# A change to a kernel

A Trainium2 kernel in raw Bass. Each change is traced through the code before it is run; then its result is given, and at the end why.

## The inputs

From the reference program:

~~~python
D_MODEL = 1024
BATCH = 1
SEQ = 512
DEPTH = 2
CHUNK = 64
N_EVEN = (DEPTH + 1) // 2
N_ODD = DEPTH // 2
LRU_WIDTH = 512
LRU_BLOCKS = 8
LRU_BLOCK = LRU_WIDTH // LRU_BLOCKS
LRU_CONV = 4
LRU_C = 8.0
SB_HEADS = 8
SB_HEAD_DIM = 64
SB_WIDTH = SB_HEADS * SB_HEAD_DIM
SB_QBLOCK = 128
EVEN_IN = 2 * LRU_WIDTH + 3 * SB_WIDTH
EVEN_MIX = LRU_WIDTH + SB_WIDTH
SW_HEADS = 16
SW_KV_HEADS = 4
SW_GROUPS = SW_HEADS // SW_KV_HEADS
SW_HEAD_DIM = 64
SW_WINDOW = 128
SW_WINDOW_CHUNKS = SW_WINDOW // CHUNK
ODD_IN = (SW_HEADS + 2 * SW_KV_HEADS) * SW_HEAD_DIM
ROPE_THETA = 10000.0
D_FF = 2816
FFN_CONV = 3
RMS_EPS = 1e-6
kernel_name = "hybrid_rglru_stickbreak_swa_convffn"
~~~

The reference program's inputs, by name, type and shape:

~~~text
x: float32 [1, 512, 1024]
positions: int32 [1, 512]
even_w_in: float32 [1, 1024, 2560]
even_conv_w: float32 [1, 4, 512]
even_conv_b: float32 [1, 512]
lru_w_a: float32 [1, 8, 64, 64]
lru_b_a: float32 [1, 8, 64]
lru_w_x: float32 [1, 8, 64, 64]
lru_b_x: float32 [1, 8, 64]
lru_lambda: float32 [1, 512]
even_w_out: float32 [1, 1024, 1024]
odd_w_qkv: float32 [1, 1024, 1536]
odd_sinks: float32 [1, 16]
odd_w_o: float32 [1, 1024, 1024]
ffn_w_up: float32 [2, 1024, 5632]
ffn_conv_w: float32 [2, 3, 5632]
ffn_conv_b: float32 [2, 5632]
ffn_w_down: float32 [2, 2816, 1024]
norm_mix_pre: float32 [2, 1024]
norm_mix_post: float32 [2, 1024]
norm_ffn_pre: float32 [2, 1024]
norm_ffn_post: float32 [2, 1024]
~~~

## The kernel

This version passes the check below. Parts that the changes do not touch are left out, as marked.

~~~python
from contextlib import ExitStack
import numpy as np
import concourse.bass as bass
from concourse import mybir
F32 = mybir.dt.float32
F32R = mybir.dt.float32r
BF16 = mybir.dt.bfloat16
I32 = mybir.dt.int32
ALU = mybir.AluOpType
ACT = mybir.ActivationFunctionType
AX = mybir.AxisListType
P = 128
T = 512
# ... lines 14 to 18 left out
HD = 64
# ... lines 20 to 22 left out
CHUNK = 64
NCH = T // CHUNK
KV = 4
EPS = 1e-6
SCALE = HD ** -0.5
MASKED = -1e30
RING = 3
UK = 8
DOWN_K = [(0, 8), (8, 16), (16, FT)]
N_IN, N_OUT, N_UP, N_DOWN, N_QKV = 10, 4, FT, 4 * len(DOWN_K), 6
U_IN = 0
U_OUT = [N_IN, 0]
U_UP = [U_OUT[0] + N_OUT, 0]
U_DOWN = [U_UP[0] + N_UP, 0]
U_QKV = U_DOWN[0] + N_DOWN
U_OUT[1] = U_QKV + N_QKV
U_UP[1] = U_OUT[1] + N_OUT
# ... lines 40 to 48 left out
def group_of(u):
    shift = 0
    for layer in range(2):
        if u >= U_DOWN[layer] + N_DOWN:
            shift += G_SHIFT
        elif u >= U_DOWN[layer]:
            return U_DOWN[layer] - shift + (u - U_DOWN[layer]) // len(DOWN_K)
    return u - shift
# ... lines 57 to 59 left out
ROPE_UNITS = [U_QKV + j for j in (0, 1, 3, 4, 5)]
U_LAST_OUT = U_OUT[1] + 3
OWN_SLOT = U_UP + [U_LAST_OUT]
SW_STEPS = 2 * KV
HALVED = {U_UP[0], U_UP[0] + 1, U_QKV, U_QKV + 1, U_UP[1], U_UP[1] + 1}
# ... lines 65 to 77 left out
    for layer in range(2):
# ... lines 79 to 89 left out
def build(nc, io, out):
    es = ExitStack()
    def sem(name):
        return es.enter_context(nc.semaphore(name))
# ... lines 94 to 133 left out
    cos_t = place("cos_t", [P, T], F32)
    sin_t = place("sin_t", [P, T], F32)
# ... lines 136 to 150 left out
    def inbig(name, shape, dt):
        t = at(name, shape, dt, big.at_)
        big.at_ += size(shape, dt)
        assert big.at_ <= where[0], name
        return t
    SPAN = sum(T - P * j for j in range(TT))
    OFF = [0, T, 2 * T, T + (T - P)]
# ... lines 158 to 182 left out
    for layer in range(2):
        x_at = big0 + (1 + layer) * DT * T * 4
        w_lo.append(at(f"w_lo_x{layer}", [P, UK, 2, P], F32R, x_at))
        w_raw.append(at(f"w_raw_x{layer}", [P, UK, 2, P], F32, x_at))
        w_hi.append(at(f"w_hi_x{layer}", [P, UK, 2, P], F32R, x_at + DT * T * 4))
    for slots, t in ((w_lo, hx_lo), (w_raw, hx_lo_f32)):
        slots.append(t[:, :, HALF:T].rearrange("p k (b n) -> p k b n", b=2))
    big.at_ = big0
    y_hi = inbig("y_hi", [P, DT, T], F32R)
    y_lo = inbig("y_lo", [P, DT, T], F32R)
    mix0 = big.at_
    big.at_ = mix0
    qr = inbig("qr", [P, KV, NCH, 2, CHUNK], F32)
    kk = at("kk", [P, KV, T], F32, tmp0)
    assert tmp0 + KV * T * 4 <= big0
    v1 = inbig("v1", [P, TT, KV * HD], F32)
    v1s = inbig("v1s", [P, TT, KV * HD], F32)
    rp, rsw = [], []
# ... lines 201 to 208 stand in the diff
    x_tok = at("x_tok", [P, TT, D], F32, m_at + TT * D * 4)
    last_gain = at("last_gain", [P, D], F32, tables_at)
    ps = es.enter_context(nc.psum_tensor("ps", [P, 8 * T], F32))
    def bank(b, n=1):
        return ps[:, T * b:T * (b + n)]
    OUT0_BANKS = [6, 0, 4, 2]
    def tokens_of(h):
        return slice(HALF * h, HALF * h + HALF)
    def halves(t):
        return t.rearrange("p (h c) -> p h c", h=2)
    def out_tile(u, b0, b):
        if u in HALVED:
            return bank(b0, 2).rearrange("p (h b c) -> p b h c", h=2, b=2)[:, b]
        return halves(bank(b0 + b))
    def group_banks(g):
        if g == G_QKV + N_QKV - 1:
            return 0
        if g >= G_OUT1:
            return (2, 0, 4)[(g - N_IN) % 3]
        if N_IN <= g < N_IN + N_OUT:
            return OUT0_BANKS[g - N_IN]
        return 2 * (g % 3) if g < N_IN else 2 * ((g - N_IN) % 3)
    def out_half_bank(u, h):
        return bank((6, 3)[h] if u == U_LAST_OUT else group_banks(group_of(u)) + h)
    S_BANKS, T_BANK, O_BANK = 4, 6, 7
# ... lines 234 to 237 left out
    const_in, vec_in, pos_in, gates_in, sink_in = (sem(n) for n in (
        "const_in", "vec_in", "pos_in", "gates_in", "sink_in"))
    x_loaded = [sem(f"x_loaded{q}") for q in range(4)]
    first_in = [sem(f"first_in{n}") for n in range(8)]
    first_hi, first_lo, pregain_in = sem("first_hi"), sem("first_lo"), sem("pregain_in")
    w_loaded = [sem(f"w_loaded{s}") for s in range(RING + 3)]
    w_hi_done, w_lo_done, unit_done, group_evac = (sem(n) for n in (
        "w_hi_done", "w_lo_done", "unit_done", "group_evac"))
    half_mm, half_evac = sem("half_mm"), sem("half_evac")
    zeroed, consts_cast, vec_mm, vec_done, xt_mm, xt_copied = (sem(n) for n in (
        "zeroed", "consts_cast", "vec_mm", "vec_done", "xt_mm", "xt_copied"))
    hx_hi_done, hx_ready, post_t, x_new, m_first = (sem(n) for n in (
        "hx_hi_done", "hx_ready", "post_t", "x_new", "m_first"))
    sq_done, sum_done, ms_mm, std_done, rcol_done, diag_done, bc_mm, rbc_done = (sem(n) for n in (
        "sq_done", "sum_done", "ms_mm", "std_done", "rcol_done", "diag_done", "bc_mm", "rbc_done"))
    psq_done, psum_done, pms_mm, pstd_done, prcol_done, pdiag_done, pbc_mm = (sem(n) for n in (
        "psq_done", "psum_done", "pms_mm", "pstd_done", "prcol_done", "pdiag_done", "pbc_mm"))
    ahalf_mm, ahalf_evac = sem("ahalf_mm"), sem("ahalf_evac")
    setup_v, setup_a = sem("setup_v"), sem("setup_a")
    xc_center, xc_tap, gate_mm, gate_act, lru_act, lru_dve = (sem(n) for n in (
        "xc_center", "xc_tap", "gate_mm", "gate_act", "lru_act", "lru_dve"))
    y_hi_done, y_ready = sem("y_hi_done"), sem("y_ready")
    ya_hi_done, ya_ready, yb_hi_done, yb_ready = (sem(n) for n in ("ya_hi_done", "ya_ready", "yb_hi_done", "yb_ready"))
    z_mm, abs_done, exp_done, ln_done, sp_done, sp_hi_done, sp_lo_done = (sem(n) for n in (
        "z_mm", "abs_done", "exp_done", "ln_done", "sp_done", "sp_hi_done", "sp_lo_done"))
# ... lines 263 to 269 stand in the diff
    s_mm, smax_done, negm_done, p_done, ex_done, sw_step, pn_done, pt_mm, pt_copied, o_mm = (sem(n) for n in (
        "s_mm", "smax_done", "negm_done", "p_done", "ex_done", "sw_step", "pn_done", "pt_mm", "pt_copied", "o_mm"))
    last_gain_in, xtok_mm, xtok_copied, mtok_mm, mtok_sq, mtok_done = (sem(n) for n in (
        "last_gain_in", "xtok_mm", "xtok_copied", "mtok_mm", "mtok_sq", "mtok_done"))
    tok_sum, tok_std, tok_rms, out_done, stored = (sem(n) for n in ("tok_sum", "tok_std", "tok_rms", "out_done", "stored"))
    PHASES = [U_IN, U_OUT[0], U_UP[0], U_DOWN[0], U_QKV, U_OUT[1], U_UP[1], U_DOWN[1]]
# ... lines 276 to 285 left out
    def sw_kw(s, c):
        return HD if s % 2 == 0 and c == 0 else P
    def by_head(t):
        return t.rearrange("p (h c) -> p h c", h=2)
    def y_tokens(t, s):
        kv, hf = s // 2, s % 2
        return t[:, 2 * kv:2 * kv + 2, HALF * hf:HALF * hf + HALF].rearrange("p g (c t) -> p g c t", t=CHUNK)
# ... lines 293 to 299 stand in the diff
    def piece_signal(n, early, done):
        return done if n >= 6 else early
    def piece_wait(engine, n, early, done):
        if n >= 6:
# ... lines 304 to 307 left out
    def _(sp_):
        def slot_free(u, i=None, per=0):
            if i is not None:
                sp_.wait_ge(unit_done, i * per + (u - RING + 1))
            elif slot_before(u) >= 0:
                sp_.wait_ge(unit_done, slot_before(u) + 1)
        def load(u, src, dst=None):
            s = slot(u)
            sp_.dma_start(w_raw[s][:] if dst is None else dst, src).then_inc(w_loaded[s], 16)
# ... lines 317 to 321 left out
        def load_cols(u, w, c0):
            slot_free(u)
            load(u, cols(w, c0), whole(slot(u)))
        w_in, w_qkv = io["even_w_in"][0], io["odd_w_qkv"][0]
        order = [1024, 1536, 2048, 0, 256, 1280, 1792, 2304, 512, 768]
        sp_.dma_start(const[:], io["consts"]).then_inc(const_in, 16)
        xv = io["x"][0].rearrange("(t p) d -> p t d", p=P)
        for q in range(4):
            sp_.dma_start(x_in[:, :, 256 * q:256 * q + 256], xv[:, :, 256 * q:256 * q + 256]).then_inc(x_loaded[q], 16)
            if q == 0:
                sp_.dma_start(vrow[0:16, 0, :], io["norm_mix_pre"].rearrange("l (i c) -> (l i) c", c=P)).then_inc(pregain_in, 16)
# ... lines 333 to 343 left out
        for src, n in rows:
            sp_.dma_start(vrow[row:row + n, 0, :], src).then_inc(vec_in, 16)
            row += n
        for layer in range(2):
# ... lines 348 to 350 left out
            sp_.dma_start(vrow[0:2 * n, 1 + 2 * layer, :], wv[0:2 * n]).then_inc(vec_in, 16)
            sp_.dma_start(vrow[0:n, 2 + 2 * layer, :], wv[2 * n:3 * n]).then_inc(vec_in, 16)
            sp_.dma_start(vrow[n:2 * n, 2 + 2 * layer, :], bv).then_inc(vec_in, 16)
        load_cols(2, w_in, order[2])
        sp_.dma_start(pos_i[:], io["positions"][0:1, :].broadcast_to([P, T])).then_inc(pos_in, 16)
        sp_.dma_start(sink_row[:], io["odd_sinks"][0:1, :].broadcast_to([P, 16])).then_inc(sink_in, 16)
        sp_.wait_ge(zeroed, 1)
        for g, name in enumerate(("lru_w_a", "lru_w_x")):
            wv = io[name][0].rearrange("(i a) c d -> a c i d", a=2)
            for a in range(2):
                sp_.dma_start(gate_w[64 * a:64 * a + 64, g, :, 64 * a:64 * a + 64], wv[a]).then_inc(gates_in, 16)
        for u in range(3, N_IN):
            load_cols(u, w_in, order[u])
# ... lines 364 to 379 stand in the diff
                    a, b = kv % 2, 1 - kv % 2
                    sp_.dma_start(kk[HD * b:HD * b + HD, kv, :], kk[HD * a:HD * a + HD, kv, :]).then_inc(k_copied, 16)
                sp_.wait_ge(v_raw, 4)
                sp_.dma_start(v1s[0:64, 1:TT, :], v1[64:128, 0:TT - 1, :]).then_inc(v_shift, 16)
                sp_.dma_start(v1s[64:128, 1:TT, :], v1[0:64, 1:TT, :]).then_inc(v_shift, 16)
                for i in (2, 3, 4):
                    swap_halves(i)
                    load_cols(U_OUT[1] + i - 2, io["odd_w_o"][0], 256 * (i - 2))
                sp_.wait_ge(unit_done, U_QKV + N_QKV)
                load_cols(U_LAST_OUT, io["odd_w_o"][0], 768)
                sp_.wait_ge(rope_done, 12)
                sp_.dma_start(last_gain[:], io["norm_ffn_post"][1:2, :].broadcast_to([P, D])).then_inc(last_gain_in, 16)
            if layer == 0:
                for j in range(N_OUT):
                    load_cols(U_OUT[0] + j, io["even_w_out"][0], 256 * j)
# ... lines 395 to 399 left out
            if layer == 0:
                sp_.wait_ge(av_mm, SB_HEADS)
            else:
                sp_.wait_ge(o_mm, SW_STEPS)
# ... lines 404 to 409 left out
            with sp_.Fori(0, 4) as i:
                for c, (k0, k1) in enumerate(DOWN_K):
                    u = U_DOWN[layer] + c
                    slot_free(u, i, RING)
                    src = w_down[k0 * P:k1 * P, bass.ds(i * 256, 256)].rearrange("(k p) n -> p k n", p=P)
                    load(u, src, whole(slot(u), k1 - k0))
        for t in range(TT):
            for h in range(2):
                half = slice(h * D // 2, (h + 1) * D // 2)
                sp_.wait_ge(out_done, 2 * t + h + 1)
                sp_.dma_start(out[0, P * t:P * t + P, half], m_tok[:, t, half]).then_inc(stored, 16)
        sp_.wait_ge(stored, 16 * 2 * TT)
    @block.gpsimd
    def _(pool):
        pool.memset(gate_w[:], 0.0).then_inc(zeroed, 1)
        for e in range(4):
            pool.wait_ge(zeroed, e + 1)
            pool.memset(kzs[HD * (1 - e % 2):HD * (1 - e % 2) + HD, e, :], 0.0).then_inc(zeroed, 1)
        def pre_norm(p):
            for i in range(1, DT):
                pool.wait_ge(sq_done, DT * p + i + 1)
                if i == 1:
                    if p:
                        pool.wait_ge(pms_mm, 2 * p)
                    ins = pool.tensor_tensor(sumsq[:], sq[0][:], sq[1][:], ALU.add)
                else:
                    pool.wait_ge(sum_done, pre_sums(p) + i - 1)
                    ins = pool.tensor_tensor(sumsq[:], sumsq[:], sq[i % 2][:], ALU.add)
                ins.then_inc(sum_done, 1)
        def whole_sums(bi, n):
            for i in range(1, n):
                pool.wait_ge(psq_done, post_squares(bi) + i + 1)
                if i == 1:
                    pool.wait_ge(ms_mm, bi + 1)
                    ins = pool.tensor_tensor(sumsq[:], sq[0][:], sq[1][:], ALU.add)
                else:
                    pool.wait_ge(psum_done, post_sums(bi) + i - 1)
                    ins = pool.tensor_tensor(sumsq[:], sumsq[:], sq[i % 3][:], ALU.add)
                ins.then_inc(psum_done, 1)
        def half_sums(bi, h):
            for j in range(2):
                q = 2 + 3 * h + j
                pool.wait_ge(psq_done, post_squares(bi) + q + 1)
                for b in range(2):
                    pool.wait_ge(psum_done, post_sums(bi) + 1 + 4 * h + 2 * j + b)
                    pool.tensor_tensor(sumsq[:, tokens_of(h)], sumsq[:, tokens_of(h)], sq[q % 3][:, tokens_of(b)], ALU.add).then_inc(psum_done, 1)
# ... lines 456 to 467 left out
    def _(act):
        def split_hi(u, k=UK, i=None, per=RING, cnt=0):
            s = slot(u)
            at_ = loaded_at(u)
            act.wait_ge(w_loaded[s], at_ if i is None else i * cnt + at_)
            act.activation(w_hi[s][:, 0:k], w_raw[s][:, 0:k], ACT.Copy).then_inc(w_hi_done, 1)
# ... lines 474 to 528 left out
        def sb_hi(h):
            act.wait_ge(sp_done, h + 1)
            act.activation(sp_hi[:], sp[:], ACT.Copy).then_inc(sp_hi_done, 1)
# ... lines 532 to 536 left out
        def sb_out(h):
            rows = slice(HD * (h % 2), HD * (h % 2) + HD)
            act.wait_ge(av_mm, h + 1)
            act.activation(yb_hi[rows, h // 2, :], bank(sb_set(h))[rows, :], ACT.Copy).then_inc(yb_hi_done, 1)
# ... lines 541 to 544 left out
        def lru_gates():
            for t in range(LT):
                for b, (dst, bias) in enumerate(((lru_r, V_BA), (lru_i, V_BX))):
                    act.wait_ge(gate_mm, 2 * t + b + 1)
                    act.activation(dst[:, t, :], bank(6 + b), ACT.Sigmoid, bias=col(bias + t)).then_inc(gate_act, 1)
# ... lines 550 to 588 left out
        act.activation(ya_hi[:], xc[:], ACT.Copy).then_inc(ya_hi_done, 1)
        sb_out(SB_HEADS - 1)
        sines()
        def whole_squares(bi, i, u):
            for b in range(2):
                if b == 0:
                    act.wait_ge(m_first, full_tiles(bi) + i + 1)
                else:
                    act.wait_ge(unit_done, u + 1)
                post_square(bi, 2 * i + b, bank(group_banks(group_of(u)) + b))
        def half_square(bi, h, j, u):
            if h == 0:
                act.wait_ge(ahalf_mm, a_halves(bi) + j + 1)
            else:
                act.wait_ge(unit_done, u + 1)
            post_square(bi, 6 + h if bi == 1 else 2 + 3 * h + j, out_half_bank(u, h))
        def half_out(bi, h, j, u):
            i = 3 if bi == 1 else 1 + j
            half_square(bi, h, j, u)
            act.activation(m[:, 2 * i:2 * i + 2, tokens_of(h)], halves(out_half_bank(u, h)),
                           ACT.Copy).then_inc(group_evac if h else ahalf_evac, 1)
        def raw(i):
            u = ROPE_UNITS[i]
            act.wait_ge(unit_done, u + 1)
# ... lines 613 to 619 stand in the diff
                act.wait_ge(x_new, 2 * DT * bi + DT * h + i + 1)
                act.activation(hx_hi[:, i, tokens_of(h)], x[:, i, tokens_of(h)], ACT.Identity,
                               scale=gain(which, layer, i)).then_inc(hx_hi_done, 1)
            act.preload_act_table_set("sqrt_and_others")
# ... lines 624 to 628 left out
            for i in range(DT):
                hi(0, i)
                if i == (4 if bi == 1 else 3):
                    split_hi(splits[0])
# ... lines 633 to 651 left out
        def ffn_up(layer, j, u, i=None):
            f = FT * layer + j
            g = group_of(u)
            act.wait_ge(scaled, f + 1)
            if i is not None or j or layer:
                act.wait_ge(prod_done, f)
            act.activation(cg[:], ug[:], ACT.Identity, scale=col(ffn_vec(layer, 2, j)), bias=col(ffn_vec(layer, 3, j))).then_inc(center, 1)
            act.wait_ge(group_evac, evacuated(g) if i is None else i * RING + evacuated(g))
            if i is not None or j or layer:
                act.wait_ge(g_ready, f)
            act.activation(cv[:], uv[:], ACT.Identity, scale=col(ffn_vec(layer, 2, j + FT)), bias=col(ffn_vec(layer, 3, j + FT))).then_inc(center, 1)
            v = split_at(layer, u)
            if v is not None:
                split_hi(v, i=i, cnt=32)
            act.wait_ge(tapped, 4 * f + 3)
            act.activation(cg[:], cg[:], ACT.Gelu_apprx_tanh).then_inc(gelu_done, 1)
            act.wait_ge(prod_done, f + 1)
            act.activation(tile_(g_hi, j), cv[:], ACT.Copy).then_inc(g_hi_done, 1)
        def token_squares(u, mp, b):
# ... lines 671 to 673 left out
                    act.wait_ge(mtok_sq, TT * mp)
            else:
                act.wait_ge(unit_done, u + 1)
            for t in (2 * b, 2 * b + 1):
# ... lines 678 to 688 stand in the diff
                for c in range(3):
                    u = U_DOWN[layer] + 3 * mp + c
                    v = u + 2
                    if v < U_DOWN[layer] + N_DOWN:
                        k0, k1 = DOWN_K[(3 * mp + c + 2) % 3]
                        split_hi(v, k1 - k0)
# ... lines 695 to 707 left out
                    if mp < 2 and c < 2:
                        for i in range(4 * mp + 2 * c, 4 * mp + 2 * c + 2):
                            act.wait_ge(xtok_mm, i + 1)
                            act.activation(x_tok[:, :, P * i:P * i + P], bank(6 + i % 2).rearrange("p (t c) -> p t c", c=P),
                                           ACT.Copy).then_inc(xtok_copied, 1)
        out_projection(0)
        boundary(0, 2, 0, [U_OUT[0] + j for j in (1, 2, 3)], [U_UP[0] + j for j in (1, 2, 3)])
        ffn(0)
        boundary(1, 0, 1, [U_QKV - 1], [U_QKV + j for j in range(3)])
        raw(1)
        split_hi(U_QKV + 3)
        split_hi(U_QKV + 4)
        act.wait_ge(unit_done, U_V + 1)
        for t in range(TT):
            c0 = T * group_banks(group_of(U_V)) + 256 * t
# ... lines 723 to 729 stand in the diff
            if s >= 2:
                act.wait_ge(pt_mm, 2 * (s - 1))
            bk = bank(S_BANKS, 2).rearrange("p (e k) -> p e k", k=P)
            for e in range(8):
                kw = sw_kw(s, e % 4)
                act.activation(prob[s % 2][:, e, 0:kw], bk[:, e, 0:kw], ACT.Exp, bias=narrow[:, o, e:e + 1],
                               accum_out=narrow[:, o + 1, e:e + 1]).then_inc(p_done, 1)
            act.wait_ge(sinkm_done, s + 1)
            act.activation(narrow[:, o + 2, 0:8], narrow[:, o + 3, 0:8], ACT.Exp).then_inc(ex_done, 1)
        def sw_copy(s, q):
            act.wait_ge(pt_mm, 2 * s + q + 1)
            if s >= 2:
                act.wait_ge(o_mm, s - 1)
            act.activation(probT[s % 2][:, 4 * q:4 * q + 4, :], bank(T_BANK).rearrange("p (e k) -> p e k", k=P),
                           ACT.Copy).then_inc(pt_copied, 1)
# ... lines 745 to 763 stand in the diff
        ffn(1)
    @block.vector
    def _(dve):
        def split_lo(u, k=UK, i=None):
            s = slot(u)
            dve.wait_ge(w_hi_done, u + 1 if i is None else i * RING + (u + 1))
            dve.tensor_tensor(w_lo[s][:, 0:k], w_raw[s][:, 0:k], w_hi[s][:, 0:k], ALU.subtract).then_inc(w_lo_done, 1)
        def inverse_rms(p):
# ... lines 772 to 776 left out
            for t in range(TT):
                ins = dve.tensor_scalar(diag[:, t, :], ident, rcol[:, t:t + 1], None, ALU.mult)
            ins.then_inc(diag_done, 1)
        def post_inverse(bi, h):
# ... lines 781 to 783 left out
            for t in (2 * h, 2 * h + 1):
                ins = dve.tensor_scalar(diag[:, t, :], ident, rcol[:, t:t + 1], None, ALU.mult)
            ins.then_inc(pdiag_done, 1)
        def spread(p):
            dve.wait_ge(bc_mm, p + 1)
            dve.tensor_copy(rbc[:], bank(6)).then_inc(rbc_done, 1)
# ... lines 790 to 819 left out
        chain = sem("setup_chain")
        made = [0]
        def step(ins):
            made[0] += 1
            ins.then_inc(chain, 1)
# ... lines 825 to 885 left out
        def evac_k(n, t):
# ... lines 887 to 891 left out
            for a in range(2):
                rows = slice(HD * a, HD * a + HD)
                ins = dve.scalar_tensor_tensor(out=kzs[rows, (2 * t + a) % 4, :], in0=bank(half_bank(n))[rows, :], scalar=SCALE,
                                               in1=rbc[rows, :], op0=ALU.mult, op1=ALU.mult)
            ins.then_inc(half_evac, 1)
        def evac_v(n, c0):
            half_done(n)
            for t in (2 * (n % 2), 2 * (n % 2) + 1):
                ins = dve.tensor_scalar(v0[:, t, c0:c0 + 256], bank(half_bank(n))[:, 256 * (t % 2):256 * (t % 2) + 256], rcol[:, t:t + 1], None, ALU.mult)
# ... lines 901 to 983 left out
        def m_copy(bi, i, u):
            for b in range(2):
                dve.wait_ge(psq_done, post_squares(bi) + 2 * i + b + 1)
                ins = dve.tensor_copy(m[:, 2 * i + b, :], bank(group_banks(group_of(u)) + b))
# ... lines 988 to 994 left out
        def boundary(bi, post, pre, last, splits):
            def normed(h, i):
                j = i // 2 - (4 - len(last))
                if i % 2 == 0 and j >= 0:
                    if h == 0:
                        dve.wait_ge(ahalf_evac, a_halves(bi) + j + 1)
                    else:
                        dve.wait_ge(group_evac, evacuated(group_of(last[j])))
# ... lines 1003 to 1006 left out
            def add(h, i):
                dve.wait_ge(post_t, 2 * DT * bi + DT * h + i + 1)
                dve.tensor_tensor(x[:, i, tokens_of(h)], x[:, i, tokens_of(h)], bank(6 + h)[:, HALF:T], ALU.add).then_inc(x_new, 1)
# ... lines 1010 to 1039 left out
        def ffn_up(layer, j, u, i=None):
            f = FT * layer + j
            g = group_of(u)
            b0 = group_banks(g)
            dve.wait_ge(unit_done, u + 1 if i is None else i * RING + (u + 1))
            if i is not None or j or layer:
                dve.wait_ge(tapped, 4 * f)
            dve.tensor_tensor(halves(ug[:]), out_tile(u, b0, 0), halves(rbc[:]), ALU.mult).then_inc(scaled, 1)
            dve.tensor_tensor(halves(uv[:]), out_tile(u, b0, 1), halves(rbc[:]), ALU.mult).then_inc(group_evac, 1)
            for s in (1, 2):
                for b, (src, dst) in enumerate(((ug, cg), (uv, cv))):
                    if s == 1:
                        dve.wait_ge(center, 2 * f + b + 1)
                    else:
                        dve.wait_ge(tapped, 4 * f + b + 1)
                    dve.scalar_tensor_tensor(out=dst[:, s:], in0=src[:, 0:T - s], scalar=col(ffn_vec(layer, 2 - s, j + FT * b)),
                                             in1=dst[:, s:], op0=ALU.mult, op1=ALU.add).then_inc(tapped, 1)
            v = split_at(layer, u)
            if v is not None:
                split_lo(v, i=i)
            dve.wait_ge(gelu_done, f + 1)
            dve.wait_ge(tapped, 4 * f + 4)
            dve.tensor_tensor(cv[:], cg[:], cv[:], ALU.mult).then_inc(prod_done, 1)
            dve.wait_ge(g_hi_done, f + 1)
            dve.tensor_tensor(tile_(g_lo, j), cv[:], tile_(g_hi, j), ALU.subtract).then_inc(g_ready, 1)
        def token_gains(u, mp, b):
# ... lines 1066 to 1069 left out
            if mp == 3:
                dve.tensor_reduce(narrow[:, ts, 4], narrow[:, ts, 0:4], AX.X, ALU.add).then_inc(tok_sum, 1)
            g = last_gain[:, 256 * mp:256 * mp + 256].unsqueeze(1).broadcast_to([P, 2, 256])
            dve.tensor_tensor(m_tok[:, ts, 256 * mp:256 * mp + 256], bank(group_banks(group_of(u)) + b).rearrange("p (t c) -> p t c", t=2),
# ... lines 1074 to 1079 left out
            dve.wait_ge(mtok_done, 2 * mp + b + 1)
            dve.wait_ge(xtok_copied, DT)
            for t in (2 * b, 2 * b + 1):
                for h in range(2):
                    half = slice(h * D // 2, (h + 1) * D // 2)
# ... lines 1085 to 1095 stand in the diff
                for c in range(3):
                    u = U_DOWN[layer] + 3 * mp + c
                    v = u + 2
                    if v < U_DOWN[layer] + N_DOWN:
                        k0, k1 = DOWN_K[(3 * mp + c + 2) % 3]
                        split_lo(v, k1 - k0)
                    if c == 2 and layer == 0 and mp < 3:
                        m_copy(1, mp, u)
                    if c == 2 and layer == 1:
                        for b in range(2):
                            token_gains(u, mp, b)
        out_projection(0)
# ... lines 1108 to 1136 stand in the diff
            o = 4 * (s % 2)
            top = by_head(narrow[:, o, 0:8])
            dve.wait_ge(s_mm, s + 1)
            if s >= 2:
                dve.wait_ge(ex_done, s - 1)
            bk = bank(S_BANKS, 2).rearrange("p (h c k) -> p h c k", h=2, c=4)
            if s % 2 == 0:
                dve.tensor_reduce(top[:, :, 0], bk[:, :, 0, 0:HD], AX.X, ALU.max)
# ... lines 1145 to 1150 left out
            dve.tensor_tensor(by_head(narrow[:, o + 3, 0:8]), sink_of(sink, s), top, ALU.add).then_inc(sinkm_done, 1)
        def sw_norm(s):
            o = 4 * (s % 2)
            dve.wait_ge(ex_done, s + 1)
            dve.tensor_tensor(narrow[:, o + 1, 0:8], narrow[:, o + 1, 0:8], narrow[:, o + 2, 0:8], ALU.add).then_inc(sw_step, 1)
# ... lines 1156 to 1159 left out
            if s % 2 == 0:
                pr = prob[s % 2][:, 0:8:4, 0:HD]
                dve.tensor_tensor(pr, pr, by_head(r)[:, :, 0:1].broadcast_to([P, 2, HD]), ALU.mult)
# ... lines 1163 to 1165 left out
                pr = prob[s % 2][:, e0:e1, :]
                dve.tensor_tensor(pr, pr, r[:, e0:e1].unsqueeze(2).broadcast_to([P, e1 - e0, P]), ALU.mult).then_inc(pn_done, 1)
        def sw_lo(s):
            dve.wait_ge(y_hi_done, s + 1)
# ... lines 1170 to 1195 stand in the diff
    @block.tensor
    def _(pe):
        def three(dst, s_hi, s_lo, r_hi, r_lo, first, last):
            pe.matmul(dst, s_hi, r_hi, start=first, stop=False)
            pe.matmul(dst, s_hi, r_lo, start=False, stop=False)
            return pe.matmul(dst, s_lo, r_hi, start=False, stop=last)
        def unit_ready(u, i=None):
            pe.wait_ge(w_lo_done, u + 1 if i is None else i * RING + (u + 1))
        def banks_free(g, i=None):
            if i is not None:
                pe.wait_ge(group_evac, i * RING + evacuated(g - 3))
            elif g >= 3:
                q = g - G_QKV
                if 3 <= q <= 7:
                    pe.wait_ge(rope_cos, {3: 2, 4: 4, 5: 6, 6: 8, 7: 10}[q])
                elif q == 8:
                    pe.wait_ge(ex_done, SW_STEPS)
# ... lines 1213 to 1217 left out
        def columns(u, ks, src, b0, k_first=0, k_last=UK - 1, koff=0, signal_first=False, hooks=None):
# ... lines 1219 to 1227 left out
        def tokens(u, b0, hooks):
            s = slot(u)
            for t in range(TT):
                dst = ps[:, T * b0 + 256 * t:T * b0 + 256 * t + 256]
# ... lines 1232 to 1238 left out
        hx = (hx_hi, hx_lo)
        y = (y_hi, y_lo)
        gg = (g_hi, g_lo)
        def mean_square(p):
            if p:
                pe.wait_ge(pstd_done, 2 * p)
            pe.wait_ge(sum_done, pre_sums(p + 1))
            for t in range(TT):
                last = pe.matmul(bank(7)[:, t:t + 1], sumsq[:, P * t:P * t + P], ones[:, 0:1], start=t == 0, stop=t == TT - 1)
            last.then_inc(ms_mm, 1)
# ... lines 1249 to 1273 left out
        def spread(n):
            pe.wait_ge(diag_done, n + 1)
            pe.matmul(bank(6), ones, diag[:].rearrange("p t c -> p (t c)"), start=True, stop=True).then_inc(bc_mm, 1)
# ... lines 1277 to 1287 left out
        def unit(u, src, i=None, hooks=None):
            g = group_of(u)
            banks_free(g, i)
            unit_ready(u, i)
            columns(u, range(UK), src, group_banks(g), signal_first=src is y, hooks=hooks).then_inc(unit_done, 1)
# ... lines 1293 to 1330 left out
        def half(n):
            u, b = n // 2, n % 2
            dst = bank(half_bank(n))
# ... lines 1334 to 1352 left out
        def sb_z(h):
# ... lines 1354 to 1359 left out
            for j in (0, 1, 3, 2):
                dst = ps[:, T * sb_set(h) + OFF[j]:T * sb_set(h) + OFF[j] + T - P * j]
# ... lines 1362 to 1397 left out
        def out_whole(layer, ks, first=False, end=False):
# ... lines 1399 to 1407 left out
        def out_half(layer, j, h, k, first, last):
            u = U_OUT[layer] + j
            hi, lo = mixer_out(layer, k)
            for b in range(2):
                dst = out_half_bank(u, h)[:, tokens_of(b)]
                ins = three(dst, *weights(u, k, b), hi[:, tokens_of(h)], lo[:, tokens_of(h)], first and b == 0, last and b == 1)
            return ins
        def down_half(u, h, k, k0):
            for b in range(2):
                dst = bank(group_banks(group_of(u)) + h)[:, tokens_of(b)]
                ins = three(dst, *weights(u, k - k0, b), g_hi[:, k, tokens_of(h)], g_lo[:, k, tokens_of(h)],
                            k == 0 and b == 0, k == FT - 1 and b == 1)
            return ins
        def first_half(u, h, k):
            for b in range(2):
                dst = bank(group_banks(group_of(u)) + h)[:, tokens_of(b)]
                ins = three(dst, *weights(u, k, b), hx_hi[:, k, tokens_of(h)], hx_lo[:, k, tokens_of(h)], k == 0 and b == 0,
# ... lines 1425 to 1457 left out
        def out_halves(layer):
            bi = 2 * layer
            for h in range(2):
                step = 0
                for j in (1, 2, 3):
# ... lines 1463 to 1478 left out
                    last.then_inc(unit_done if h else ahalf_mm, 1)
        def down_halves():
            for h in range(2):
                for c, (k0, k1) in enumerate(DOWN_K):
# ... lines 1483 to 1493 left out
                    if h:
                        last.then_inc(unit_done, 1)
                if h == 0:
                    last.then_inc(ahalf_mm, 1)
        def first_units(bi, u):
# ... lines 1499 to 1510 left out
            for k in range(UK):
                pe.wait_ge(hx_ready, 2 * DT + 2 * DT * bi + k + 1)
                for j in range(2):
                    last = first_half(u + j, 1, k)
                    if k == UK - 1:
                        last.then_inc(unit_done, 1)
            if bi == 1:
# ... lines 1518 to 1524 stand in the diff
            u0 = U_UP[layer]
            first_units(bi, u0)
            for j in range(3, 5):
                unit(u0 + j, hx)
            with pe.Fori(1, 6) as i:
                for j in range(RING):
                    unit(u0 + 2 + j, hx, i=i)
            for j in range(20, FT):
                unit(u0 + j, hx)
            g_up = group_of(U_DOWN[layer])
            for mp in range(3 + layer):
                b0 = group_banks(g_up + mp)
# ... lines 1537 to 1540 left out
                for c, (k0, k1) in enumerate(DOWN_K):
# ... lines 1542 to 1544 left out
                    if layer == 0:
                        columns(u, range(k1 - k0), gg, b0, k_last=FT - 1, koff=k0, signal_first=c == 2).then_inc(unit_done, 1)
                        continue
                    for t in range(TT):
                        dst = ps[:, T * b0 + 256 * t:T * b0 + 256 * t + 256]
# ... lines 1550 to 1555 left out
                    last.then_inc(unit_done, 1)
# ... lines 1557 to 1563 left out
        def sw_scores(s):
            kv, hf = s // 2, s % 2
            if s == 0:
                pe.wait_ge(k_copied, 64)
                pe.wait_ge(v_raw, TT)
            else:
                pe.wait_ge(ex_done, s)
            pe.wait_ge(rope_done, 4 + 2 * (kv + 1))
            for c in range(4):
                kw = sw_kw(s, c)
                k0 = max(CHUNK * (4 * hf + c - 1), 0)
                for h in range(2):
                    rows = slice(HD * h, HD * h + HD)
                    dst = bank(S_BANKS + h)[:, P * c:P * c + kw]
                    last = pe.matmul(dst, qr[rows, kv, 4 * hf + c].rearrange("p g t -> p (g t)"), kk[rows, kv, k0:k0 + kw],
                                     start=True, stop=True)
            last.then_inc(s_mm, 1)
        def sw_turn(s, q):
            pe.wait_ge(pn_done, 2 * s + q + 1)
            if s or q:
                pe.wait_ge(pt_copied, 2 * s + q)
            for c in range(4):
                kw = sw_kw(s, c)
                last = pe.transpose(bank(T_BANK)[0:kw, P * c:P * c + P], prob[s % 2][:, 4 * q + c, 0:kw], ident)
            last.then_inc(pt_mm, 1)
        def sw_values(s):
            kv, hf = s // 2, s % 2
            pe.wait_ge(pt_copied, 2 * s + 2)
            if s:
                pe.wait_ge(y_ready, s)
            else:
                pe.wait_ge(v_shift, 32)
            for cc in range(4):
                c = 4 * hf + cc
                kw = sw_kw(s, cc)
                v = v1[0:HD, 0] if c == 0 else (v1[:, (c - 1) // 2] if c % 2 else v1s[:, c // 2])
                for h in range(2):
                    last = pe.matmul(bank(O_BANK)[HD * h:HD * h + HD, P * cc:P * cc + P], v[:, HD * kv:HD * kv + HD],
                                     probT[s % 2][0:kw, 4 * h + cc, :], start=True, stop=True)
            last.then_inc(o_mm, 1)
        def out_first(ks):
            out_whole(1, ks, first=ks[0] == 0)
        def out_a(j, ks):
            for k in ks:
                last = out_half(1, j, 0, k, k == 0, k == UK - 1)
            if ks[-1] == UK - 1:
                last.then_inc(ahalf_mm, 1)
        def out_begin(j):
            banks_free(group_of(U_OUT[1] + j))
            unit_ready(U_OUT[1] + j)
        out_halves(0)
# ... lines 1615 to 1666 stand in the diff
        pe.wait_ge(y_ready, 8)
        out_whole(1, [6, 7], end=True)
        out_halves(1)
        ffn(1, 2)
# ... lines 1671 to 1685 left out
def kernel(**inputs):
# ... lines 1687 to 1690 left out
    for name in _INS + ["consts"]:
        a = _consts() if name == "consts" else np.ascontiguousarray(inputs[name])
        arrays[f"in_{name}"] = a
        io[name] = nc.dram_tensor(f"in_{name}", a.shape, mybir.dt.from_np(a.dtype), kind="ExternalInput").ap()
# ... lines 1695 to 1698 left out
~~~

## The check

Each version is built for the chip and then run in the instruction-level simulator with its race detector on. The run must end, and the outputs must be finite and agree with the reference within bounds. A version can fail by a data race, a semaphore race, a deadlock, NaN or inf, wrong values, a read of memory that it has not written, or a refusal by the build. The simulator fills memory that was never written with NaN and refuses most reads of bytes that still belong to an earlier tile.

## Change 1, to the kernel above

~~~diff
--- before.py
+++ after.py
@@ -201,8 +201,8 @@
     for i in range(2):
         if i:
             w_hi.append(at("w_hi_o", [P, UK, 2, P], F32R, big.at_))
-        rp.append([inbig(f"rp{i}{b}", [P, T], F32) for b in range(2)])
-        rsw.append([inbig(f"rsw{i}{b}", [P, T], F32) for b in range(2)])
+        rp.append(inbig(f"rp{i}", [P, 2, T], F32))
+        rsw.append(inbig(f"rsw{i}", [P, 2, T], F32))
     prob = [inbig(f"prob{b}", [P, 8, P], F32) for b in range(2)]
     probT = [inbig(f"probT{b}", [P, 8, P], F32) for b in range(2)]
     m_tok = at("m_tok", [P, TT, D], F32, m_at)
@@ -263,7 +263,7 @@
     cum_mm, w_done, av_mm = (sem(n) for n in ("cum_mm", "w_done", "av_mm"))
     scaled, center, tapped, gelu_done, prod_done, g_hi_done, g_ready = (sem(n) for n in (
         "scaled", "center", "tapped", "gelu_done", "prod_done", "g_hi_done", "g_ready"))
-    rope_sw = [[sem(f"rope_swapped{i}{b}") for b in range(2)] for i in range(2)]
+    rope_sw = [sem(f"rope_swapped{i}") for i in range(2)]
     rope_raw, rope_tables, rope_cos, rope_mul, rope_done, v_shift, v_raw = (sem(n) for n in (
         "rope_raw", "rope_tables", "rope_cos", "rope_mul", "rope_done", "v_shift", "v_raw"))
     k_copied, sinkm_done = sem("k_copied"), sem("sinkm_done")
@@ -293,7 +293,7 @@
     def values_out():
         return bank(O_BANK).rearrange("p (c g t) -> p g c t", c=4, g=2)
     def split_at(layer, u):
-        return {0: u + 4, 1: None, 2: None}.get(u - U_UP[layer], u + 2)
+        return {0: u + 4, 1: u + 4, 2: None, 3: None}.get(u - U_UP[layer], u + 2)
     block = es.enter_context(nc.Block())
     def first_piece(n):
         return n % 2, slice(2 * (n // 2), 2 * (n // 2) + 2)
@@ -364,16 +364,15 @@
         for layer in range(2):
             if layer == 1:
                 def swap_halves(i):
-                    for b in range(2):
-                        sp_.wait_ge(rope_raw, 2 * i + b + 1)
-                        for a in range(4):
-                            c = a ^ 1
-                            sp_.dma_start(rsw[i % 2][b][32 * a:32 * a + 32, :], rp[i % 2][b][32 * c:32 * c + 32, :]).then_inc(rope_sw[i % 2][b], 16)
+                    sp_.wait_ge(rope_raw, 2 * i + 2)
+                    for a in range(4):
+                        c = a ^ 1
+                        sp_.dma_start(rsw[i % 2][32 * a:32 * a + 32], rp[i % 2][32 * c:32 * c + 32]).then_inc(rope_sw[i % 2], 16)
                 for j, c0 in enumerate((D, 0, D + KV * HD, 256)):
                     load_cols(U_QKV + j, w_qkv, c0)
                 swap_halves(0)
+                load_cols(U_QKV + 4, w_qkv, 512)
                 swap_halves(1)
-                load_cols(U_QKV + 4, w_qkv, 512)
                 load_cols(U_QKV + 5, w_qkv, 768)
                 sp_.wait_ge(rope_done, 4)
                 for kv in range(KV):
@@ -613,7 +612,7 @@
             if i >= 2:
                 act.wait_ge(rope_done, 2 * i)
             for b in range(2):
-                act.activation(halves(rp[i % 2][b][:]), out_tile(u, group_banks(group_of(u)), b), ACT.Copy,
+                act.activation(halves(rp[i % 2][:, b, :]), out_tile(u, group_banks(group_of(u)), b), ACT.Copy,
                                scale=SCALE if i else 1.0).then_inc(rope_raw, 1)
         def boundary(bi, which, layer, last, splits):
             def hi(h, i):
@@ -678,11 +677,11 @@
                 c0 = T * group_banks(group_of(u)) + 256 * t
                 act.activation(sq[b][:, 256 * (t % 2):256 * (t % 2) + 256], ps[:, c0:c0 + 256], ACT.Square, accum_out=narrow[:, t, mp:mp + 1]).then_inc(mtok_sq, 1)
         def ffn(layer):
-            for j in range(3):
+            for j in range(6):
                 ffn_up(layer, j, U_UP[layer] + j)
-            with act.Fori(0, 5) as i:
+            with act.Fori(0, 4) as i:
                 for j in range(RING):
-                    ffn_up(layer, i * RING + (3 + j), U_UP[layer] + 3 + j, i)
+                    ffn_up(layer, i * RING + (6 + j), U_UP[layer] + 6 + j, i)
             for j in range(18, FT):
                 ffn_up(layer, j, U_UP[layer] + j)
             for mp in range(4):
@@ -723,7 +722,6 @@
             act.activation(v1[:, t, :], ps[:, c0:c0 + 256], ACT.Identity, scale=rcol[:, t:t + 1]).then_inc(v_raw, 1)
         act.preload_act_table_set("natural_log_exp_and_others")
         split_hi(U_QKV + 5)
-        raw(2)
         def sw_exp(s):
             o = 4 * (s % 2)
             act.wait_ge(negm_done, s + 1)
@@ -745,19 +743,25 @@
         def sw_out(s):
             act.wait_ge(o_mm, s + 1)
             act.activation(y_tokens(y_hi, s), values_out(), ACT.Copy).then_inc(y_hi_done, 1)
-        for s in range(SW_STEPS):
+        sw_exp(0)
+        raw(2)
+        for s in range(1, SW_STEPS):
             sw_exp(s)
-            if s:
-                sw_out(s - 1)
-            if s in (1, 3, 5):
-                split_hi(U_OUT[1] + s // 2)
-            if s in (2, 4):
-                raw(2 + s // 2)
+            sw_copy(s - 1, 0)
+            if s >= 2:
+                sw_out(s - 2)
+            if s in (2, 5):
+                raw(3 + s // 5)
+            if s in (3, 4):
+                split_hi(U_OUT[1] + s - 3)
             if s == 6:
-                act.wait_ge(rope_done, 10)
-                split_hi(U_LAST_OUT)
-            sw_copy(s, 0)
-            sw_copy(s, 1)
+                split_hi(U_OUT[1] + 2)
+            sw_copy(s - 1, 1)
+        act.wait_ge(rope_done, 10)
+        split_hi(U_LAST_OUT)
+        sw_copy(SW_STEPS - 1, 0)
+        sw_out(SW_STEPS - 2)
+        sw_copy(SW_STEPS - 1, 1)
         sw_out(SW_STEPS - 1)
         out_projection(1)
         boundary(2, 2, 1, [U_OUT[1] + j for j in (1, 2, 3)], [U_UP[1] + j for j in (1, 2, 3)])
@@ -1085,11 +1089,11 @@
                     dve.scalar_tensor_tensor(out=m_tok[:, t, half], in0=m_tok[:, t, half], scalar=rcol[:, t:t + 1],
                                              in1=x_tok[:, t, half], op0=ALU.mult, op1=ALU.add).then_inc(out_done, 1)
         def ffn(layer):
-            for j in range(3):
+            for j in range(6):
                 ffn_up(layer, j, U_UP[layer] + j)
-            with dve.Fori(0, 5) as i:
+            with dve.Fori(0, 4) as i:
                 for j in range(RING):
-                    ffn_up(layer, i * RING + (3 + j), U_UP[layer] + 3 + j, i)
+                    ffn_up(layer, i * RING + (6 + j), U_UP[layer] + 6 + j, i)
             for j in range(18, FT):
                 ffn_up(layer, j, U_UP[layer] + j)
             for mp in range(4):
@@ -1108,29 +1112,38 @@
         boundary(0, (1, 0), (2, 0), [U_OUT[0] + j for j in (1, 2, 3)], [U_UP[0] + j for j in (1, 2, 3)])
         ffn(0)
         boundary(1, (3, 0), (0, 1), [U_QKV - 1], [U_QKV + j for j in range(3)])
-        def rope_finish(i):
+        def chunks_of(t):
+            return t.rearrange("p h (c t) -> p h c t", t=CHUNK)
+        def rope_cosines(i):
             u = ROPE_UNITS[i]
-            r, sw = rp[i % 2], rsw[i % 2]
             for b in range(2):
+                dve.wait_ge(rope_raw, 2 * i + 2 if u in HALVED else 2 * i + b + 1)
                 src = out_tile(u, group_banks(group_of(u)), b)
-                dve.wait_ge(rope_sw[i % 2][b], 64 * (i // 2 + 1))
-                if i == 0:
-                    ins = dve.tensor_tensor(halves(r[b][:]), src, halves(cos_t[:]), ALU.mult)
-                else:
-                    ins = dve.scalar_tensor_tensor(out=halves(r[b][:]), in0=src, scalar=SCALE, in1=halves(cos_t[:]),
-                                                   op0=ALU.mult, op1=ALU.mult)
-                ins.then_inc(rope_cos, 1)
-                dve.tensor_tensor(sw[b][:], sw[b][:], sin_t[:], ALU.mult).then_inc(rope_mul, 1)
+                dst = qr[:, i - 1, :, b, :].rearrange("p (h c) t -> p h c t", h=2)
+                dve.scalar_tensor_tensor(out=dst, in0=chunks_of(src), scalar=SCALE, in1=chunks_of(halves(cos_t[:])),
+                                         op0=ALU.mult, op1=ALU.mult).then_inc(rope_cos, 1)
+        def rope_sines(i):
+            dve.wait_ge(rope_sw[i % 2], 64 * (i // 2 + 1))
+            for b in range(2):
+                dve.tensor_tensor(rsw[i % 2][:, b, :], rsw[i % 2][:, b, :], sin_t[:], ALU.mult).then_inc(rope_mul, 1)
             for b in range(2):
                 dve.wait_ge(rope_cos, 2 * i + b + 1)
                 dve.wait_ge(rope_mul, 2 * i + b + 1)
-                if i == 0:
-                    for h in range(2):
-                        hh = slice(HD * h, HD * h + HD)
-                        dve.tensor_tensor(kk[hh, 2 * b + h, :], r[b][hh, :], sw[b][hh, :], ALU.add).then_inc(rope_done, 1)
-                else:
-                    chunks = [t[b][:].rearrange("p (c t) -> p c t", t=CHUNK) for t in (r, sw)]
-                    dve.tensor_tensor(qr[:, i - 1, :, b, :], chunks[0], chunks[1], ALU.add).then_inc(rope_done, 1)
+                q = qr[:, i - 1, :, b, :]
+                dve.tensor_tensor(q, q, rsw[i % 2][:, b, :].rearrange("p (c t) -> p c t", t=CHUNK), ALU.add).then_inc(rope_done, 1)
+        def key_products():
+            u = ROPE_UNITS[0]
+            dve.wait_ge(rope_sw[0], 64)
+            for b in range(2):
+                dve.tensor_tensor(halves(rp[0][:, b, :]), out_tile(u, group_banks(group_of(u)), b), halves(cos_t[:]), ALU.mult).then_inc(rope_cos, 1)
+                dve.tensor_tensor(rsw[0][:, b, :], rsw[0][:, b, :], sin_t[:], ALU.mult).then_inc(rope_mul, 1)
+        def key_sums():
+            for b in range(2):
+                dve.wait_ge(rope_cos, b + 1)
+                dve.wait_ge(rope_mul, b + 1)
+                for h in range(2):
+                    hh = slice(HD * h, HD * h + HD)
+                    dve.tensor_tensor(kk[hh, 2 * b + h, :], rp[0][hh, b, :], rsw[0][hh, b, :], ALU.add).then_inc(rope_done, 1)
         def sink_of(t, s):
             return by_head(t[:])[:, :, s // 2:s // 2 + 1].broadcast_to([P, 2, 4])
         def sw_max(s):
@@ -1170,26 +1183,36 @@
             dve.tensor_tensor(y_tokens(y_lo, s), values_out(), y_tokens(y_hi, s), ALU.subtract).then_inc(y_ready, 1)
         dve.tensor_tensor(cos_t[:], cos_t[:], rbc[:], ALU.mult)
         dve.tensor_tensor(sin_t[:], sin_t[:], rbc[:], ALU.mult).then_inc(rope_tables, 1)
+        dve.wait_ge(rope_tables, 1)
+        key_products()
         split_lo(U_QKV + 3)
-        dve.wait_ge(rope_tables, 1)
-        rope_finish(0)
-        split_lo(U_QKV + 4)
-        rope_finish(1)
+        key_sums()
+        rope_cosines(1)
+        rope_sines(1)
         for s in range(SW_STEPS):
             sw_max(s)
-            if s >= 2:
-                sw_lo(s - 2)
-            if s == 0:
-                split_lo(U_QKV + 5)
-            if s in (1, 3, 5):
-                rope_finish(2 + s // 2)
-            if s in (2, 4, 6):
-                split_lo(U_OUT[1] + s // 2 - 1)
+            if s >= 3 and s < 6:
+                sw_lo(s - 3)
+            if s in (0, 2):
+                split_lo(U_QKV + 4 + s // 2)
+            if s in (1, 3):
+                rope_cosines(2 + s // 2)
+                rope_sines(2 + s // 2)
+            if s in (4, 5):
+                split_lo(U_OUT[1] + s - 4)
             if s == 7:
-                split_lo(U_LAST_OUT)
+                split_lo(U_OUT[1] + 2)
             sw_norm(s)
-        sw_lo(SW_STEPS - 2)
-        sw_lo(SW_STEPS - 1)
+            if s == 5:
+                sw_lo(3)
+                rope_cosines(4)
+                rope_sines(4)
+            if s == 6:
+                sw_lo(4)
+        sw_lo(5)
+        sw_lo(6)
+        split_lo(U_LAST_OUT)
+        sw_lo(7)
         out_projection(1)
         boundary(2, (1, 1), (2, 1), [U_OUT[1] + j for j in (1, 2, 3)], [U_UP[1] + j for j in (1, 2, 3)])
         ffn(1)
@@ -1518,7 +1541,7 @@
                 banks_free(group_of(u + 2))
                 unit_ready(u + 2)
                 tokens(u + 2, group_banks(group_of(u + 2)),
-                       {(0, 2): lambda: mean_square(2), (1, 4): lambda: spread(2)}).then_inc(unit_done, 1)
+                       {(0, 2): lambda: mean_square(2), (1, 0): lambda: spread(2)}).then_inc(unit_done, 1)
             else:
                 unit(u + 2, hx, hooks={(0, 1): lambda: mean_square(bi + 1), (0, 6): lambda: spread(bi + 1)})
         def ffn(layer, bi):
@@ -1615,52 +1638,46 @@
         ffn(0, 0)
         down_halves()
         first_units(1, U_QKV)
-        unit(U_QKV + 3, hx)
+        def scores_and_turn(s):
+            sw_scores(s)
+            sw_turn(s - 2, 1)
+        def values_and_turn(s):
+            sw_values(s)
+            sw_turn(s + 1, 0)
+        unit(U_QKV + 3, hx, hooks={(1, 0): lambda: sw_scores(0)})
         unit(U_QKV + 4, hx, hooks={
-            (0, 0): lambda: sw_scores(0), (0, 7): lambda: sw_scores(1), (1, 1): lambda: sw_turn(0, 0),
-            (1, 2): lambda: sw_turn(0, 1), (1, 4): lambda: sw_values(0), (1, 6): lambda: sw_scores(2)})
+            (0, 0): lambda: sw_scores(1), (0, 3): lambda: sw_turn(0, 0),
+            (1, 2): lambda: scores_and_turn(2), (1, 5): lambda: values_and_turn(0)})
         unit(U_QKV + 5, hx, hooks={
-            (0, 0): lambda: sw_turn(1, 0), (0, 1): lambda: sw_turn(1, 1), (0, 3): lambda: sw_values(1),
-            (0, 5): lambda: sw_scores(3), (0, 7): lambda: sw_turn(2, 0), (1, 0): lambda: sw_turn(2, 1),
-            (1, 2): lambda: sw_values(2), (1, 4): lambda: sw_scores(4), (1, 6): lambda: sw_turn(3, 0),
-            (1, 7): lambda: sw_turn(3, 1)})
-        sw_values(3)
+            (0, 0): lambda: scores_and_turn(3), (0, 4): lambda: values_and_turn(1),
+            (0, 7): lambda: scores_and_turn(4), (1, 3): lambda: values_and_turn(2), (1, 5): lambda: scores_and_turn(5)})
+        values_and_turn(3)
         out_begin(0)
         pe.wait_ge(y_ready, 2)
-        out_first([0])
-        sw_scores(5)
-        out_first([1])
-        sw_turn(4, 0)
-        sw_turn(4, 1)
+        out_first([0, 1])
+        out_begin(1)
+        out_a(1, [0, 1])
         pe.wait_ge(y_ready, 4)
         out_first([2])
-        sw_values(4)
+        scores_and_turn(6)
         out_first([3])
-        sw_scores(6)
-        out_begin(1)
-        out_a(1, [0])
-        sw_turn(5, 0)
-        out_a(1, [1])
-        sw_turn(5, 1)
+        values_and_turn(4)
         out_a(1, [2, 3])
-        sw_values(5)
+        scores_and_turn(7)
+        values_and_turn(5)
         pe.wait_ge(y_ready, 5)
-        out_a(1, [4])
-        sw_scores(7)
-        out_a(1, [5])
-        sw_turn(6, 0)
+        out_a(1, [4, 5])
+        out_begin(2)
+        out_a(2, [0, 1])
         sw_turn(6, 1)
+        out_a(2, [2, 3])
+        values_and_turn(6)
         pe.wait_ge(y_ready, 6)
         out_first([4])
-        sw_values(6)
+        sw_turn(7, 1)
         out_first([5])
-        out_begin(2)
-        out_a(2, [0, 1])
-        sw_turn(7, 0)
-        out_a(2, [2, 3])
-        sw_turn(7, 1)
+        sw_values(7)
         out_a(2, [4, 5])
-        sw_values(7)
         pe.wait_ge(y_ready, 7)
         out_a(1, [6, 7])
         out_a(2, [6, 7])
~~~

### Trace

1. Hunks in order.
- `rp`/`rsw`: eight [P,T] tiles become four [P,2,T] tiles.
- `rope_sw`: four semaphores become two.
- `split_at`: 0 and 1 give u+4, 2 and 3 give None.
- SP: `swap_halves` makes 4 DMAs per unit, and the load of U_QKV+4 moves before `swap_halves(1)`.
- ACT `raw`: `rp[i%2][:, b, :]`.
- ACT and DVE `ffn`: six units peeled, Fori(0,4).
- ACT attention loop: `raw(2)`, copies, outs and splits reordered.
- DVE: cosine products go straight into `qr`; the loop is reordered.
- PE: spread hook at (1,0), and a new order of scores, turns, values and output products.

2. Space. Per i, rp and rsw were 4 tiles of 2048 bytes; now they are 2 of 4096, so 8192 either way. `w_hi_o` (8·2·128·4 = 8192 bytes) starts at `big.at_` without advancing it, so it overlays exactly rp[1] and rsw[1]. Their last user is i=3. `rope_done` counts 4 for keys, then 6, 8, 10, so `act.wait_ge(rope_done, 10)` before `split_hi(U_LAST_OUT)` covers them.

3. FFN splits. Boundary splits reach up+3. Then j=0 gives up+4, j=1 gives up+5, j=2 and 3 give none, j=4 gives up+6, j=5 gives up+7, and loop i=0 gives up+8 to up+10. No unit is skipped or doubled, and ACT and DVE share the table. Loop units run 6..8 through 15..17, then 18..21. Does up+5 at j=1 block? Its slot wants unit_done of up+2, which belongs to `first_units` and needs no evacuation of this layer's FFN groups. PE's Fori starts at unit 5 and waits for the same count. `loaded_at` is left out.

4. Swap semaphores. Four DMAs give 64, matching `64 * (i // 2 + 1)`. Can swap(2) overlap swap(0) on rope_sw[0]? swap(2) waits rope_raw 6; raw(2) waits rope_done 4; key_sums comes after DVE waited rope_sw[0] at 64. So no. For i=3, raw waits 6, past rope_sines(1)'s wait on rope_sw[1]. For i=4 it waits 8. The same chains protect rp from overwrite and rsw from a new DMA.

5. Keys. `key_products` overwrites rp[0] after rope_sw[0] reaches 64, so the DMA reads are over. It follows the rope_tables wait. `key_sums` waits cos and mul. `ident`-free inputs rp and rsw share start partitions 0 or 64.

6. Queries. `rope_cosines` writes qr[:, i-1, :, b, :] as [P,2,4,64]; src and cos_t are [P,2,4,64] too. Three free dims also appear in `y_tokens`/`values_out` operands of `sw_lo`, but that is a `tensor_tensor`; here h and c are evenly strided in `qr`, and c and t are contiguous in src and cos_t. Only src is in PSUM. Could ACT raw and this read share a bank? U_QKV+1 is in HALVED and waits 2i+2 = 4; others have tile b in bank b0+b and wait 2i+b+1. No collision. Both terms carry SCALE once: src through the scalar, rsw through raw. `rope_sines` waits cos and mul before the in-place add, and scores wait rope_done 6, 8, 10, 12.

7. Banks. QKV units sit at 0, 2, 4, 0, 2, 0 and the first three outputs at 2, 0, 4. `banks_free` waits rope_cos 2, 4, 6, 8, 10, then ex_done 8. Each cosine product follows ACT's raw read, so reuse is safe. Scores(0) now lands in banks 4 and 5 inside unit +3, guarded by `v_raw` TT, after which V's banks are read out.

8. PE inside unit +3: scores(0) needs k_copied 64, v_raw 4, rope_done 6. SP: swap(0), load +4 (needs unit_done of +1), swap(1), load +5 (needs V done), then key copies. DVE: key_products, split_lo(+3), key_sums, cosines(1), sines(1). None needs unit +3 to finish, so this closes.

9. Unit +4: split_lo(+4) follows sw_max(0), satisfied by scores(0). Scores(1) waits ex_done 1; ACT's split_hi(+5) before it only wants load +5. turn(0,0) wants pn_done 1. Scores(2) wants ex_done 2 and rope_done 8: raw(2) wants only unit +3, and DVE's sw_max(1) precedes cosines(2), so both arrive. turn(0,1) wants pt_copied 1, given by copy(0,0) after exp(1). values(0) wants pt_copied 2 and turn(1,0) pn_done 3; both come.

10. Unit +5: split_lo(+5) after sw_max(2), met by scores(2). ACT raw(3) at s=2 needs unit +4 done, which needs nothing later from ACT. scores(3) wants ex_done 3; turn(1,1) wants pn 4, pt_copied 3. values(1) wants pt_copied 4 and y_ready 1: sw_out(0) at ACT s=2, sw_lo(0) at DVE s=3 after scores(3). scores(4) wants rope_done 10, by sines(3). values(2) wants y_ready 2, by sw_lo(1) at s=4. scores(5) and turn(3,1) want ex_done 5, pn 8, pt_copied 7; all met.

11. After it: values(3) wants y_ready 3 (sw_lo(2) at s=5) and gives o_mm 4. out_begin(1) wants rope_cos 10 from cosines(4): DVE passes norm(5) and sw_lo(3), for which ACT ran sw_out(3), then raw(4) behind copy(4,0), pt_mm 9 from turn(4,0). PE issued that already, so no cycle. scores(6) wants rope_done 12, through swap(4), whose preceding load OUT+1 needs only unit +4.

12. Tail: scores(7) wants ex_done 7; values(5) wants y_ready 5, by sw_lo(4) after norm(6). out_begin(2) wants ex_done 8 and split_lo(OUT+2) at s=7, whose split_hi ran at ACT s=6. turn(6,1) wants pt_copied 13; values(6) wants 14 and y_ready 6; turn(7,0) 14, turn(7,1) 15. ACT splits U_LAST_OUT, loaded after unit_done of U_QKV+5, then copy(7,0), sw_out(6), copy(7,1). values(7) wants pt_copied 16 and y_ready 7; sw_lo(6) stands before split_lo(U_LAST_OUT). All reachable.

13. Reuse. exp(s) waits pt_mm 2(s-1), the end of turn(s-2,1); copies wait o_mm s-1; T_BANK waits pt_copied 2s+q; O_BANK waits y_ready s. Output tiles: out_first[0,1] follows y_ready 2, [2,3] follows 4, half-0 tiles 4,5 follow 5, whole 4,5 follow 6, half-0 tiles 6,7 follow 7. Splits stay in unit order on both engines.

14. The spread hook at (1,0) waits on diag_done, fed by mean_square at (0,2) through ACT and DVE, neither waiting on the V unit first in the printed lines. `tokens` internals are left out, though (1,4) fired there before.

15. No fault stands. The riskiest new access is the direct PSUM product into `qr`, closed by `dve.wait_ge(rope_raw, 2 * i + 2 if u in HALVED else 2 * i + b + 1)`. The remaining doubt is in the unseen helper lines. The forecast is a pass.

Verdict before the run: it passes the check (chance of passing: 86 in 100).

### Result

The version passed the check. It also gave the right result on a Trainium2 chip.

## Why change 1 passed

A near version failed with a data race:

~~~text
PsumBankConflict: PSUM bank conflict (core 0): DVE READ(ps) and the earlier Activation READ(ps) both use PSUM bank 0, partitions 0-31, and nothing orders them: the earlier instruction is Activation instruction #335 and engine DVE is only synchronized with Activation instructions through #334.
Prior Instruction I-1378 : ACT Activation wait:S[rope_done]>=4 out=[dt.float32@rp0_124_set:[[1024, 128], [1, 512]]] in=[dt.float32@ps_set:[[4096, 128], [1, 512]], 0, 0.125, 0] func=ActivationFunctionType.Copy  update:S[rope_raw]++1
[cut]
~~~

From that version to this one:

~~~diff
--- before.py
+++ after.py
@@ -1117,6 +1117,6 @@
         def rope_cosines(i):
             u = ROPE_UNITS[i]
-            dve.wait_ge(unit_done, u + 1)
             for b in range(2):
+                dve.wait_ge(rope_raw, 2 * i + 2 if u in HALVED else 2 * i + b + 1)
                 src = out_tile(u, group_banks(group_of(u)), b)
                 dst = qr[:, i - 1, :, b, :].rearrange("p (h c) t -> p h c t", h=2)
~~~

The easiest place to break is the query product. The old `rope_finish` read the unit's PSUM only after `dve.wait_ge(rope_sw[i % 2][b], ...)`. That count followed the swap DMAs of tile b, which followed ACT's `raw` copy of that tile, so it also kept the two engines apart wherever each tile has its own bank. The new `rope_cosines` reads the same bank before the wait on that unit's `rope_sw` count. What separates it from `raw` is `dve.wait_ge(rope_raw, 2 * i + 2 if u in HALVED else 2 * i + b + 1)`.

The near version had `dve.wait_ge(unit_done, u + 1)` there, which proves that PE finished, not that ACT's `raw` copy did. Its message names an ACT copy waiting on `rope_done` >= 4, writing `rp0` with scale 0.125 and reading bank 0. That is `raw(2)`, first tile, on U_QKV+3. The DVE instruction is not printed; it is likely the first product of `rope_cosines(2)`. Here that product needs `rope_raw` >= 5 and the second >= 6. For U_QKV+1, in `HALVED`, each tile spans both banks, so both products wait for 4. The keys keep the order through `dve.wait_ge(rope_sw[0], 64)`.

The deciding rule, that two engines' reads of one bank in the same 32-partition quadrant need an order, comes from the message. The Trainium skill's PSUM page agrees: reads against reads collide on the chip too.

The trace in hindsight. The forecast was right. Step 6 decided it: it asked whether ACT's `raw` and the DVE product could share a bank and closed that with the `rope_raw` counts, which recount correctly; step 15 named the same access. Step 9 is false in "raw(2) wants only unit +3": `act.wait_ge(rope_done, 2 * i)` also asks for 4, as step 4 had said. `key_sums` supplies it, so the conclusion stands. Step 3 rested on the left-out slot and load-count helpers, and step 14 on the left-out hook code in `tokens` and the norm code. The result settles both doubts for this program; the chip's output was also right.

To carry over. When a PSUM read is moved ahead of a DMA wait that also kept it behind another engine's read of the same bank, check that a new wait counts that reader, per tile or for both where a tile spans both banks. The matmul's completion count is not enough.
